# A change to a kernel

A Trainium2 kernel in raw Bass. Each change is traced through the code before it is run; then its result is given, and at the end why.

## The inputs

From the reference program:

~~~python
D_MODEL = 1024
BATCH = 1
SEQ = 256
DEPTH = 1
MEM_LEN = 256
HEAD_DIM = 128
ATTN_HEADS = 6
ATTN_KV_HEADS = 2
ATTN_GROUP = ATTN_HEADS // ATTN_KV_HEADS
WINDOW = 128
BLOCK = 128
ROPE_DIM = HEAD_DIM // 4
ROPE_THETA = 500000.0
LRU_WIDTH = 768
LRU_BLOCKS = 6
LRU_BLOCK_W = LRU_WIDTH // LRU_BLOCKS
CONV_WIDTH = 4
CONV_LEFT = CONV_WIDTH // 2
LRU_C = 8.0
MEM_HEADS = 4
N_BRANCH = 3
PEER_HEADS = 8
PEER_KEYS = 128
PEER_EXPERTS = PEER_KEYS * PEER_KEYS
PEER_QDIM = 256
PEER_HALF = PEER_QDIM // 2
PEER_TOPK = 16
PEER_CHUNK = 128
EPS = 1e-6
NEG_INF = -1e30
ATTN_Q_W = ATTN_HEADS * HEAD_DIM
ATTN_KV_W = ATTN_KV_HEADS * HEAD_DIM
MEM_Q_W = MEM_HEADS * HEAD_DIM
GATE_W = N_BRANCH * D_MODEL
IN_W = ATTN_Q_W + 2 * ATTN_KV_W + 2 * LRU_WIDTH + MEM_Q_W + GATE_W
DEPTH_2 = 2
MIX_WIDTH = 512
N_BRANCH_2 = 4
RET_HEADS = 4
RET_DK = MIX_WIDTH // RET_HEADS
RET_DV = MIX_WIDTH // RET_HEADS
RET_CHUNK = 128
ROPE_BASE = 10000.0
CONV_CH = MIX_WIDTH
CONV_WIDTH_2 = 31
SWA_HEADS = 8
def setup_inputs(seed=0):
    out = dict(first_inputs(seed))
    for name, value in second_inputs(seed + 1).items():
        if name != "x":
            out[name + "_2"] = value
    return out
def setup_inputs(seed=0):
    import zlib
    import numpy as np
    out = dict(_drawn_inputs(seed))
    spreads = {}
    factors = {'attn_sink': 8.0, 'lru_br': 2.734, 'swa_sinks_2': 2.986, 'g_mem': 2.724, 'lru_bi': 2.96}
    for name, (base, spread) in spreads.items():
        noise = np.random.default_rng([zlib.crc32(name.encode()), seed]).standard_normal(out[name].shape)
        drawn = base * np.exp(spread * noise) if base else spread * noise
        out[name] = __import__('jax').numpy.asarray(drawn.astype(out[name].dtype))
    for name, factor in factors.items():
        out[name] = (out[name] * factor).astype(out[name].dtype)
    return out
~~~

## The kernel

This version passes the check below. Parts that the changes do not touch are left out, as marked.

~~~python
import numpy as np
import concourse.bass as bass
from concourse import mybir
ALU = mybir.AluOpType
ACT = mybir.ActivationFunctionType
AXIS_X = mybir.AxisListType.X
F32 = mybir.dt.float32
F32R = mybir.dt.float32r
U32 = mybir.dt.uint32
I32 = mybir.dt.int32
P = 128
TOKENS, D = 256, 1024
TILES = TOKENS // P
KD = D // P
# ... lines 15 to 23 left out
PEER_HEADS, KEYS, TOPK = 8, 128, 16
# ... lines 25 to 34 left out
BRANCH_ORDER = (0, 1, 3, 2)
CONV_STEPS_FIRST = 26
D_FF = 2816
KF = D_FF // P
# ... lines 39 to 41 left out
SKEW = 384
# ... lines 43 to 76 left out
def shape_constants():
# ... lines 78 to 112 left out
    one = np.zeros((P, SKEW), f)
    one[bucket_of(np.maximum(dist, 0))[inside], np.arange(SKEW)[inside]] = 1
# ... lines 115 to 123 left out
STREAM_BANKS, SIDE = 3, 3
RAW_SLOTS, SPLIT_SLOTS = 3, 4
AHEAD = SPLIT_SLOTS - 1
SETS, GROUP = 3, 4
GROUPS = TOKENS // GROUP
# ... lines 129 to 139 left out
def units_gated(r):
    return sum(tokens_gated(j) > 0 for j in range(r + 1))
# ... lines 142 to 145 left out
        self.hi, self.lo = hi, lo
# ... lines 147 to 177 left out
        self.e, self.sem, self.count = engine, k.sem(name), 0
# ... lines 179 to 182 left out
class Kernel:
    def __init__(self, nc, dram, out):
# ... lines 185 to 188 left out
        self.bank = [nc.alloc_psum_tensor(f"stream_bank{i}", [P, 512], F32) for i in range(STREAM_BANKS)]
        self.bank += [nc.alloc_psum_tensor(f"side_bank{i}", [P, 512], F32) for i in range(5)]
        self.free = [self.sem(f"bank_free{i}") for i in range(8)]
        self.uses, self.over, self.bank_of = [0] * 8, {}, {}
# ... lines 193 to 196 left out
    def sem(self, name):
        if name not in self.sems:
            self.sems[name] = self.nc.alloc_semaphore(name)
        return self.sems[name]
    def lo_count(self):
        U = self.place_of
        alone = [(U["peer_v", 0] + AHEAD, U["cg.0", 0] + AHEAD)]
# ... lines 204 to 206 left out
        for n in range(len(self.plan)):
            turns = 2 if U["p_attn", 0] + AHEAD <= n < U["peer_q", 0] + AHEAD else 8
            by = "dve" if n % turns == 0 or any(a <= n < b for a, b in alone) else "pool"
            if U["peer_u", 0] + AHEAD <= n < U["peer_v", 0] + AHEAD:
# ... lines 211 to 214 left out
    def width(self, n):
        return self.plan[n][1].shape[-1]
    def place(self, name, shape, dtype=F32, at=None):
        size = 4 * int(np.prod(shape[1:]))
        size = (size + 31) // 32 * 32
        if at is None:
# ... lines 221 to 229 left out
    def pair(self, name, shape, at=None):
        size = 4 * int(np.prod(shape[1:]))
        hi = self.place(name + "_hi", shape, F32R, at)
        lo = self.place(name + "_lo", shape, F32R, None if at is None else at + size)
        return Pair(hi, lo)
# ... lines 235 to 238 left out
    def small(self, name, n):
        if name not in self.small_at:
            a = self.smalls_used
            self.smalls_used += n
            assert self.smalls_used <= self.smalls.shape[1], name
            self.small_at[name] = a
        a = self.small_at[name]
        return self.smalls[:, a:a + n]
# ... lines 247 to 262 left out
    def mixer_tiles(self, phase):
# ... lines 264 to 266 left out
        self.hT = self.pair("hT", [P, KD, TOKENS])
        self.branch = self.pair("branch", [P, 16, TOKENS])
        self.memT = self.pair("memT", [P, KD, TOKENS], at=self.top - 2 * 16 * 4 * TOKENS)
# ... lines 270 to 277 left out
        at = self.addr(self.gates)
# ... lines 279 to 282 left out
        self.vm = self.place("vm", [P, TILES, MIX])
# ... lines 284 to 287 left out
        self.S = [self.place(f"S{i}", [P, 512]) for i in range(2)]
        self.PT = self.place("PT", [P, 512])
        self.lru_t = self.place("t1", [P, 2, TOKENS])
        self.rope_c, self.rope_s = self.place("rope_c", [P, TOKENS]), self.place("rope_s", [P, TOKENS])
        self.pos_i = self.place("pos_i", [P, TOKENS], I32, at=self.addr(self.lru_b))
        self.ang, self.kk = (self.place(n, [P, TOKENS], at=self.addr(self.lru_i) + 1024 * i)
# ... lines 294 to 299 stand in the diff
        self.h2T = self.pair("h2T", [P, KD, TOKENS])
        self.slot_T = self.place("slot_T", [P, 4, TOKENS])
        x, tail = self.addr(self.X), self.top
        first, second = (x, x + 3072, tail), (x + 1024, x + 4096, x + 6144)
        self.distance = [self.place(f"distance{i}", [P, 2, P], at=first[i]) for i in range(SETS)]
        self.first_hot = [self.place(f"first_hot{i}", [P, 2, P], F32R, at=first[i]) for i in range(SETS)]
# ... lines 306 to 311 stand in the diff
        self.scaled = self.place("scaled", [P, KD, TOKENS], at=ex + 36 * 1024)
        self.inverse_nf = self.place("inverse_nf", [P, TOKENS], at=ex + 44 * 1024)
        self.squares2 = self.place("squares2", [P, TILES, D], at=ex + 60 * 1024)
        self.squares3 = self.place("squares3", [P, TILES, D], at=ex + 52 * 1024)
        at = [ex + TOPK_AT]
# ... lines 317 to 323 left out
        self.sub_keys = in_experts("sub_keys", [P, HP, KEYS])
        self.scores = [in_experts(f"key_scores{t}", [P, HP, KEYS]) for t in range(TILES)]
# ... lines 326 to 336 left out
    def layer_tiles(self, phase):
# ... lines 338 to 340 left out
        at, c = 0, {}
# ... lines 342 to 348 left out
        self.hT2 = self.pair("hT2", [P, KD, TOKENS])
        self.t1, self.t2 = self.place("t1b", [P, 2, TOKENS]), self.place("t2b", [P, 2, TOKENS])
        overlay = self.top
        self.ys = self.pair("ys", [P, 16, TOKENS])
# ... lines 353 to 373 left out
        self.lnb = self.place("gmlp_ln", [P, 2 * MIX], at=self.addr(self.ys.hi) + 12 * 1024)
        self.ws = self.place("gmlp_ws", [P, 4 * P])
        self.bs = self.place("gmlp_bs", [P, 4 * P])
        self.hidden = self.pair("hidden", [P, KF, TOKENS], at=overlay)
        at = self.addr(self.gates2)
        self.XG = self.place("X_gained", [P, TILES, D], at=at + 8192)
        self.sumT = self.pair("sumT", [P, KD, TOKENS], at=at)
# ... lines 381 to 389 left out
class Head:
    def __init__(self, k, kind, h, layer=0):
        self.kind, self.h = kind, h
        if kind == "swa":
# ... lines 394 to 398 left out
            self.segments, self.scale = [(0, 0, P), (1, 0, TOKENS)], SWA_DIM ** -0.5
# ... lines 400 to 407 left out
        else:
            self.place = place = h if kind == "mem" else MEM_HEADS + h
            self.number = place
            self.segments, self.scale = [(t, 0, TOKENS) for t in range(TILES)], HEAD ** -0.5
# ... lines 412 to 421 left out
            else:
                self.q = lambda t: k.qm[:, h, t * P:(t + 1) * P]
                self.k = lambda k0, kn: k.km[:, h, k0:k0 + kn]
                self.v = lambda kt: k.vm[:, kt, h * P:(h + 1) * P]
# ... lines 426 to 428 left out
        self.mx, self.den, self.es = (k.small(f"{n}{place}", 2) for n in ("mx", "den", "es"))
# ... lines 430 to 437 left out
def pe_program(k):
    nc, pe = k.nc, k.nc.tensor
    mm, U, at = nc.tensor.matmul, k.place_of, Rounds(k)
    unit_mm, tm_mm = k.sem("unit_mm"), k.sem("tm_mm")
    rotation, turn, tm_count = [0, 1, 2], [0], [0]
    k.mm_done = {}
    def take(b, label):
        if k.uses[b]:
            pe.wait_ge(k.free[b], k.uses[b])
        k.uses[b] += 1
        k.over[label] = (k.free[b], k.uses[b])
        k.bank_of[label] = b
        return k.bank[b]
    def mm3(out, l, r, start, stop):
        mm(out, l.hi, r.hi, start=start, stop=False)
        mm(out, l.hi, r.lo, start=False, stop=False)
        return mm(out, l.lo, r.hi, start=False, stop=stop)
# ... lines 455 to 458 left out
    def fm_half(key, i, rhs, half, ready):
        n = U[key, i]
        if half == 0:
            unit(n)
            take(rotation[turn[0] % len(rotation)], (key, i))
            turn[0] += 1
        w, bank = Pair(k.unit_hi[n % SPLIT_SLOTS], k.unit_lo[n % SPLIT_SLOTS]), k.bank[k.bank_of[key, i]]
        for c in range(half * KD // 2, (half + 1) * KD // 2):
            pe.wait_ge(*ready(c))
            last = mm3(bank[:, 0:TOKENS], w.at(lambda t: t[:, c * P:(c + 1) * P]), rhs.at(lambda t: t[:, c, :]),
                       c == 0, c == KD - 1)
        if half:
            last.then_inc(unit_mm, 1)
            at.unit = n + 1
    def fm_unit(key, i, rhs, chunks, outs=1, ready=None):
        n = U[key, i]
        w = unit(n)
        bank = take(rotation[turn[0] % len(rotation)], (key, i))
        turn[0] += 1
        for j in range(outs):
            for c in range(chunks):
                if ready is not None:
                    pe.wait_ge(*ready(c))
                a = (j * chunks + c) * P
                last = mm3(bank[:, j * TOKENS:(j + 1) * TOKENS], w.at(lambda t: t[:, a:a + P]),
                           rhs.at(lambda t: t[:, c, :]), c == 0, c == chunks - 1)
        last.then_inc(unit_mm, 1)
        at.unit = n + 1
    def tm_unit(key, i, lhs, first, chunks, width, banks, start, stop, ready=None):
        n = U[key, i]
        w = unit(n)
        wd = min(width, 512)
        ends = [(t, h) for t in range(TILES) for h in range(len(banks[t]))]
        for c in range(chunks):
            if ready is not None:
                pe.wait_ge(*ready(first + c))
            for t, h in ends:
                last = mm3(banks[t][h][:, 0:wd], lhs.at(lambda x: x[:, first + c, t * P:(t + 1) * P]),
                           w.at(lambda x: x[:, c * width + h * wd:c * width + (h + 1) * wd]),
                           start and c == 0, stop and c == chunks - 1)
                if stop and c == chunks - 1:
                    if (t, h) == ends[-1]:
                        k.mm_done[key, i, t, h] = (unit_mm, n + 1)
                    else:
                        last.then_inc(tm_mm, 1)
                        tm_count[0] += 1
                        k.mm_done[key, i, t, h] = (tm_mm, tm_count[0])
        last.then_inc(unit_mm, 1)
        at.unit = n + 1
    def close_banks(key, units, lhs_of, ready_of, banks):
        last_units = range(units - CLOSING, units)
        ends = [(t, h) for t in range(TILES) for h in range(2)]
        for t, h in ends:
            for i in last_units:
                n = U[key, i]
                if (t, h) == ends[0]:
                    pe.wait_ge(*k.lo_ready[n])
                    pe.wait_ge(*ready_of(i))
                s, cols = n % SPLIT_SLOTS, slice(h * 512, (h + 1) * 512)
                last = mm3(banks[t][h][:, :], lhs_of(i).at(lambda x: x[:, t * P:(t + 1) * P]),
                           Pair(k.unit_hi[s][:, cols], k.unit_lo[s][:, cols]), False, i == units - 1)
                if (t, h) == ends[-1]:
                    last.then_inc(unit_mm, 1)
                    k.mm_done[key, i, t, h] = (unit_mm, n + 1)
                elif i == units - 1:
                    last.then_inc(tm_mm, 1)
                    tm_count[0] += 1
                    k.mm_done[key, i, t, h] = (tm_mm, tm_count[0])
        at.unit = U[key, units - 1] + 1
    def keep_warm(name):
        bank = take(SIDE + 4, ("warm", name))
# ... lines 530 to 532 left out
    def norm_turns(x, name, scaled=True):
        for k2 in range(KD // 2):
            bank = take(SIDE + k2, (name, k2))
# ... lines 536 to 547 left out
    def token_rows(name):
        bank = take(SIDE + 4, (name, "rows"))
# ... lines 550 to 553 left out
    def open_units(units, pair, name, turns, ready):
        for key, i in units[0:2]:
            fm_half(key, i, pair, 0, ready)
        for _ in turns:
            pass
        fm_half(*units[2], pair, 0, ready)
        token_rows(name)
        for key, i in units:
# ... lines 562 to 569 stand in the diff
    def head(s, ready):
        bank = take(SIDE + s.place % 2, ("score", s.number))
        for sem, count in ready:
            pe.wait_ge(sem, count)
        for (t, k0, kn), (a, _) in zip(s.segments, s.where):
# ... lines 575 to 580 left out
        bank = take(SIDE + 2, ("turn", s.number))
# ... lines 582 to 588 left out
        bank = take(SIDE + 3, ("head", s.number))
        pe.wait_ge(*k.over["turn", s.number])
# ... lines 591 to 598 left out
    def project_out(key, lhs, ready, turns=iter(())):
        for half in range(2):
            banks = [[take(SIDE + 2 * half + t, (key, half, t))] for t in range(TILES)]
            for u in range(4):
                tm_unit(key, half * 4 + u, lhs, 2 * u, 2, 512, banks, u == 0, u == 3, ready if half == 0 else None)
# ... lines 604 to 612 left out
    def mixer():
# ... lines 614 to 624 left out
        def lru_gates(i):
            for kind in range(2):
                bank = take(SIDE + 4, ("lru", i, kind))
# ... lines 628 to 657 left out
        def rope():
            for c in ROPE_ORDER:
                while not at.reached("qk", c):
                    yield
                bank = take(SIDE + 2 + ROPE_ORDER.index(c) % 2, ("rope", c))
# ... lines 663 to 668 left out
        def attention():
            while not at.reached("qm", MEM_HEADS - 1) or "rope_tables" not in at.stages:
                yield
            yield from pipeline([head(Head(k, "mem", h), [k.over["qm", h], k.over["km", h], k.over["vm", 1]])
# ... lines 673 to 678 left out
        def memory_rows():
            bank = take(SIDE + 4, ("memory_rows",))
# ... lines 681 to 683 left out
            last.then_inc(k.sem("memory_rows"), 1)
        def main():
            for i in range(MEM_HEADS):
                fm_unit("km", i, k.memT, KD, ready=chunks_of("nm") if i == 0 else None)
# ... lines 688 to 694 stand in the diff
            for key, n in MIXER_FM:
                for i in range(n):
                    fm_unit(key, i, k.hT, KD)
                    yield
# ... lines 699 to 703 left out
            for key, n, first, chunks in SPANS:
# ... lines 705 to 710 left out
                part = k.branch.at(lambda t: t[:, first:first + chunks, :])
                outs = 2 if chunks == 4 else 1
                for i in range(KD // outs):
                    fm_unit(key, i, part, chunks, outs)
# ... lines 715 to 719 left out
    def peer():
        for i in range(3, 2 * PEER_HEADS):
            fm_unit("peer_q", i, k.turned_sums, KD)
        def scores(t):
            for b4 in range(4):
                bank = take(SIDE + b4, ("scores", t, b4))
# ... lines 726 to 730 left out
        def turn_slots(t):
            bank = take(SIDE + 4, ("slots", t))
# ... lines 733 to 737 left out
        def spread_gates(g):
            bank = take(SIDE + g % 2, ("gates", g))
            for half in range(2):
                n = 2 * g + half
                first, second = k.first_hot[n % SETS], k.second_hot[n % SETS]
                pe.wait_ge(k.sem("first_hot"), n + 1)
                pe.wait_ge(k.sem("second_hot"), n + 1)
                for j in range(2):
                    out = bank[:, (2 * half + j) * P:(2 * half + j + 1) * P]
                    mm(out, first[:, j, :], second[:, j, 0, :], start=True, stop=False)
                    last = mm(out, first[:, j, :], second[:, j, 1, :], start=False, stop=True)
                last.then_inc(k.sem("gates_mm"), 1)
# ... lines 750 to 752 left out
        for r in range(KEYS):
            fm_unit("peer_u", r, k.h2T, KD, ready=(lambda c: (k.sem("scaled_lo"), c // 2 + 1)) if r == 0 else None)
            if r == 1:
                scores(1)
            if r in SLOTS_TURN:
                turn_slots(SLOTS_TURN.index(r))
# ... lines 759 to 771 stand in the diff
        for _ in norm_turns(k.XG if l == 0 else k.X, name("n1")):
            pass
        def bias_tables():
            for _ in range(BIAS_ROUND):
                yield
            bank = take(SIDE, ("bias",))
# ... lines 778 to 784 left out
        def convolution():
# ... lines 786 to 791 left out
            bank = take(SIDE + 4, (name("conv_stats"),))
# ... lines 793 to 820 left out
        def gating():
            while not at.reached(name("gu"), KM - 1) or name("conv_stats") not in at.stages:
                yield
            for i in range(KM):
                bank = take(SIDE + 4, (name("gating"), i))
# ... lines 826 to 837 left out
        def retention():
            for c in range(8):
# ... lines 840 to 843 left out
                bank = take(SIDE + 2 + (c + 1) % 2, (name("rot"), c))
# ... lines 845 to 853 left out
        def retention_head(h):
            g = RET_HEADS * l + h
            bank = take(SIDE + 2, (name("ret_score"), h))
# ... lines 857 to 862 left out
            bank = take(SIDE + 3, (name("ret_y"), h))
# ... lines 864 to 873 left out
            bank = take(SIDE + 2, (name("ret_turn"), h))
# ... lines 875 to 882 left out
        def swa_square_sum(i):
            yield
            bank = take(SIDE + i % 2, (name("swa_sum"), i))
# ... lines 886 to 961 left out
        turn[0] = STREAM_BANKS
# ... lines 963 to 967 left out
        banks = [[take(SIDE + 2 * t + h, (name("ffn_out"), t, h)) for h in range(2)] for t in range(TILES)]
# ... lines 969 to 976 left out
def act_program(k):
    nc, act = k.nc, k.nc.scalar
    activation, U, at = nc.scalar.activation, k.place_of, Rounds(k)
    unit_mm, own = k.sem("unit_mm"), Own(k, act, "act_own")
    def hi(n):
# ... lines 982 to 985 left out
        if n >= SPLIT_SLOTS:
            act.wait_ge(unit_mm, n - SPLIT_SLOTS + 1)
# ... lines 988 to 991 left out
        at.unit = n + 1
        return n
    def evict(key, i, dst, func=ACT.Copy, **kw):
        n = advance(key, i)
        b = k.bank_of[key, i]
        act.wait_ge(unit_mm, n + 1)
        activation(dst, k.bank[b][:, 0:TOKENS], func, **kw).then_inc(k.free[b], 1)
    def evict_token_major(key, dst, width, func=ACT.Copy):
        for t in range(TILES):
            act.wait_ge(unit_mm, at.unit)
            activation(dst[:, t, :], k.bank[SIDE + t][:, 0:width], func).then_inc(k.free[SIDE + t], 1)
    def norm_squares(name, x, ready, junk):
# ... lines 1004 to 1007 left out
        for (t, h), (sem, count) in ready:
# ... lines 1009 to 1012 left out
    def norm_stats(name, x, ready, junk):
        norm_squares(name, x, ready, junk).then_inc(k.sem("norm_squares"), 1)
        r = k.small(name + "_r", TILES)
        act.wait_ge(k.sem("norm_sums"), STATS[name])
        activation(r, r, ACT.Sqrt, scale=1.0 / D).then_inc(k.sem("norm_roots"), 1)
    def norm_hi(name, gcol, out):
        for k2 in range(KD // 2):
            act.wait_ge(k.sem("norm_turned"), TURNS[name] + k2 + 1)
            for j in range(2):
                c = 2 * k2 + j
                last = activation(out.hi[:, c, :], k.bank[SIDE + k2][:, j * TOKENS:(j + 1) * TOKENS], ACT.Identity,
                                  scale=k.col(gcol, c))
            last.then_inc(k.sem("norm_hi"), 1)
            yield
    def split_hi(dst, src, sem, scale=1.0):
        activation(dst, src, ACT.Copy, scale=scale).then_inc(k.sem(sem), 1)
    def head(s):
# ... lines 1030 to 1033 left out
        src, scale = (k.bank[b], s.scale) if s.bias is None else (s.S, 1.0)
# ... lines 1035 to 1056 left out
        split_hi(s.out.hi, k.bank[SIDE + 3][s.rows, 0:TOKENS], "head_hi")
        yield
    def mixer():
        halves = [(t, h) for t in range(TILES) for h in range(2)]
        act.wait_ge(k.sem("ones_set"), 1)
        activation(k.small("root_t", 1), k.ones[:, 0:1], ACT.Sqrt)
        act.wait_ge(k.sem("landed_base"), 32)
        memory = norm_hi("nm", "g_mem", k.memT)
        hi(0)
        next(memory)
        next(memory)
        hi(1)
        next(memory)
        next(memory)
        hi(2)
        norm_stats("nm", k.m_in, [(th, (k.sem("landed_m_in"), 16)) for th in halves], k.squares)
        hgb, hb, c8, ya = k.small("hgb", 24), k.small("hb", 24), k.small("c8", 12), k.small("ya", 12)
# ... lines 1074 to 1080 left out
        def tables():
# ... lines 1082 to 1089 left out
            activation(ya, ya, ACT.Exp, scale=-1.0).then_inc(k.sem("lam_exp"), 1)
# ... lines 1091 to 1093 left out
        def lru_gates(i):
            j, bank = i % LRU_BATCH, k.bank[SIDE + 4]
            for kind in range(2):
# ... lines 1097 to 1103 left out
                for d in range(2):
                    last = activation(dst[:, j, d, :], bank[:, d * TOKENS:(d + 1) * TOKENS], ACT.Tanh, scale=0.5,
                                      bias=hb[:, kind * 12 + d * 6 + i:kind * 12 + d * 6 + i + 1])
                last.then_inc(k.free[SIDE + 4], 1)
                if kind == 0:
                    act.wait_ge(*k.over["lru", i, 0])
                    for func, to in ((ACT.Tanh, b_), (ACT.Exp, a_)):
                        for d in range(2):
                            c = c8[:, d * 6 + i:d * 6 + i + 1]
                            activation(to[:, j, d, :], a_[:, j, d, :], func, scale=c, bias=c)
                yield
            yield
        def lru():
# ... lines 1117 to 1121 left out
            for half in range(LRU_BLOCKS // LRU_BATCH):
# ... lines 1123 to 1126 left out
                activation(b_[:, :, :, :], b_[:, :, :, :], ACT.Sqrt, scale=-0.25).then_inc(k.sem("lru_roots"), 1)
# ... lines 1128 to 1130 left out
                for i in blocks:
                    yield
                    act.wait_ge(k.sem("lru_gated"), i + 1)
                    split_hi(k.branch.hi[:, 6 + i, :], k.lru_t[:, 0, :], "lru_hi")
# ... lines 1135 to 1142 left out
        def attention():
            while not at.reached("qm", MEM_HEADS - 1) or "rope_tables" not in at.stages:
                yield
            act.wait_ge(unit_mm, U["vm", 3] + 1)
# ... lines 1147 to 1151 left out
        def main():
            for i in range(MEM_HEADS):
                advance("km", i)
                yield
            for u in range(4):
                advance("vm", u)
                yield
# ... lines 1159 to 1166 stand in the diff
                advance("va", u)
                yield
            evict_token_major("va", k.v_a, 256)
            for i in range(LRU_BLOCKS):
                evict("xl", i, k.xl[:, i, CONV_LEFT:CONV_LEFT + TOKENS])
# ... lines 1172 to 1184 left out
            for i in range(24):
                evict("gate", i, k.gates[:, i, :], ACT.Tanh, scale=0.5, bias=hgb[:, i:i + 1])
                yield
            for key, n, first, chunks in SPANS:
                while key not in at.stages:
                    yield
                for i in range(KD // (2 if chunks == 4 else 1)):
                    advance(key, i)
                    if key == "p_lru":
                        act.wait_ge(*k.over[key, i])
                        split_hi(k.hT.hi[:, i, :], k.gates[:, 2 * KD + i, :], "merged_hi", 0.5)
# ... lines 1196 to 1210 left out
    def peer():
        for i in range(2 * PEER_HEADS):
            advance("peer_q", i)
            k2 = i - 4
            if 0 <= k2 < KD // 2:
                pair = slice(2 * k2, 2 * k2 + 2)
                act.wait_ge(*k.over["nf", k2])
                split_hi(k.h2T.hi[:, pair, :], k.scaled[:, pair, :], "scaled_hi")
# ... lines 1219 to 1233 left out
        def first_keys(g, half):
# ... lines 1235 to 1237 left out
            if n >= SETS:
                act.wait_ge(k.sem("gates_mm"), n - SETS + 1)
            away, hot = k.distance[n % SETS], k.first_hot[n % SETS]
            for j in range(tokens):
                t = g * GROUP + 2 * half + j
                last = activation(away[:, j, :], k.iota, ACT.Abs, scale=-1.0, bias=k.slot_T[:, 0, t:t + 1])
            own.then(last)
            activation(hot[:, 0:tokens, :], away[:, 0:tokens, :], ACT.Relu, scale=-1.0, bias=1.0).then_inc(
                k.sem("first_hot"), 1)
        def evict_gated(r):
            b, m = k.bank_of["peer_u", r], tokens_gated(r)
            act.wait_ge(unit_mm, U["peer_u", r] + 1)
            if m:
                if units_gated(r) > 2:
                    act.wait_ge(k.sem("unit_gated"), units_gated(r) - 2)
                last = activation(k.bank[SIDE + 2 + r % 2][:, 0:m], k.bank[b][:, 0:m],
                                  ACT.Gelu_apprx_tanh)
            if m < TOKENS:
                last = activation(k.experts[:, r, m:], k.bank[b][:, m:TOKENS], ACT.Gelu_apprx_tanh)
# ... lines 1257 to 1269 stand in the diff
            groups = groups_built(r)
            for g in groups:
                first_keys(g, 0)
            if r == KEYS - 1:
                expert_hi(0)
# ... lines 1275 to 1283 left out
        expert_hi(1)
        for j in range(KEYS):
            if j + 2 < KEYS:
                expert_hi(j + 2)
            if j <= KEYS - CLOSING:
                advance("peer_v", j)
    def both_norm_stats(name):
        sq, pieces = k.small("nl_sq", 4 * TILES), [(h, t) for t in range(TILES) for h in range(2)]
        activation(k.small(name + "_t", 1), k.ones[:, 0:1], ACT.Sqrt)
        for i, (h, t) in enumerate(pieces):
            cols = slice(h * 512, (h + 1) * 512)
            act.wait_ge(*k.over["peer_v", t, h])
# ... lines 1296 to 1300 left out
        roots = k.small("nl_r", 2 * TILES)
        act.wait_ge(k.sem("norm_sums"), STATS[name])
        activation(roots, roots, ACT.Sqrt, scale=1.0 / D).then_inc(k.sem("norm_roots"), 1)
    def layer(l):
        name = lambda s: f"{s}.{l}"
        if l == 0:
            both_norm_stats(name("n1"))
            key, units = "peer_v", KEYS
        else:
            key, units = f"ffn_out.{l - 1}", KF
            norm_stats(name("n1"), k.X, [((t, h), k.over[key, t, h]) for t in range(TILES) for h in range(2)], k.squares4)
        advance(key, units - 2)
        for _ in norm_hi(name("n1"), name("norm1"), k.hT2):
            pass
        advance(key, units - 1)
# ... lines 1316 to 1320 left out
        def convolution():
# ... lines 1322 to 1340 left out
            for i in range(KM):
                act.wait_ge(k.sem("conv_normed"), KM * l + i + 1)
                own.then(activation(k.cv[:, i, :], k.cv[:, i, :], ACT.Silu, scale=k.col(name("cln_g"), i),
                                    bias=k.col(name("cln_b"), i)))
                split_hi(k.ys.hi[:, 4 + i, :], k.cv[:, i, :], "conv_hi")
                yield
        def gating_norm():
            while not at.reached(name("gv"), 3):
                yield
            for t in range(TILES):
                yield
                ag = k.small(f"gag{t}", 2)
# ... lines 1353 to 1358 left out
        def gating():
            while not at.reached(name("gu"), KM - 1) or name("conv_stats") not in at.stages:
                yield
            for i in range(KM):
                yield
                act.wait_ge(*k.over[name("gating"), i])
                split_hi(k.ys.hi[:, 8 + i, :], k.gu[:, i, :], "gating_hi")
# ... lines 1366 to 1506 left out
def dve_program(k):
    nc, dve, V = k.nc, k.nc.vector, k.nc.vector
    U, at, own = k.place_of, Rounds(k), Own(k, dve, "dve_own")
    unit_mm, unit_hi, unit_lo = k.sem("unit_mm"), k.sem("unit_hi"), k.sem("unit_lo_dve")
# ... lines 1511 to 1521 left out
        at.unit = n + 1
# ... lines 1523 to 1530 left out
    def both_norm_sums(name):
        sq, roots = k.small("nl_sq", 4 * TILES), k.small("nl_r", 2 * TILES)
        one, both = roots[:, 0:TILES], roots[:, TILES:]
# ... lines 1534 to 1559 left out
    def half_lo(dst, src, hi, hi_done, lo_done):
        dve.wait_ge(*hi_done)
        V.scalar_tensor_tensor(dst, src, 0.5, hi, ALU.mult, ALU.subtract).then_inc(k.sem(lo_done), 1)
    def head(s):
        yield
        bank, label, n = k.bank[SIDE + s.place % 2], ("score", s.number), len(s.where)
# ... lines 1566 to 1594 left out
        V.tensor_tensor(s.out.lo, k.bank[SIDE + 3][s.rows, 0:TOKENS], s.out.hi, ALU.subtract).then_inc(k.free[SIDE + 3], 1)
        yield
    def add_out(key, res, turned=iter(())):
# ... lines 1598 to 1618 left out
    def gated_sum(gate, bank, label, outs):
        dve.wait_ge(unit_mm, U[label] + 1)
# ... lines 1621 to 1624 left out
    def mixer():
# ... lines 1626 to 1696 left out
        def lru_scan(i):
# ... lines 1698 to 1711 left out
            V.tensor_tensor(k.branch.lo[:, 6 + i, :], t1[:, 0, :], k.branch.hi[:, 6 + i, :], ALU.subtract).then_inc(
# ... lines 1713 to 1768 left out
        def main():
            rows, i_rms = k.bank[SIDE + 4][:, 0:TOKENS], k.lru_t[:, 0, :]
            for i in range(MEM_HEADS):
# ... lines 1772 to 1776 left out
                for j in ((), (0, 1), (2,), (3,))[i]:
                    b = k.bank_of["km", j]
                    dve.wait_ge(unit_mm, U["km", j] + 1)
# ... lines 1780 to 1797 left out
            for place, (key, n, first, chunks) in enumerate(SPANS):
# ... lines 1799 to 1803 left out
                for i in range(KD // outs):
# ... lines 1805 to 1810 left out
                    else:
                        dve.wait_ge(unit_mm, U[key, i] + 1)
# ... lines 1813 to 1815 left out
                    if key == "p_lru":
                        half_lo(k.hT.lo[:, i, :], total, k.hT.hi[:, i, :], (k.sem("merged_hi"), i + 1), "merged_lo")
# ... lines 1818 to 1832 left out
    def peer():
# ... lines 1834 to 1842 left out
        def scaled_lo(k2):
            pair = slice(2 * k2, 2 * k2 + 2)
            dve.wait_ge(k.sem("scaled_hi"), k2 + 1)
            V.tensor_tensor(k.h2T.lo[:, pair, :], k.scaled[:, pair, :], k.h2T.hi[:, pair, :], ALU.subtract).then_inc(
                k.sem("scaled_lo"), 1)
        for i in range(2 * PEER_HEADS):
            b = k.bank_of["peer_q", i]
            dve.wait_ge(unit_mm, U["peer_q", i] + 1)
# ... lines 1851 to 1902 left out
        def second_keys(g, half):
# ... lines 1904 to 1906 left out
            if n >= SETS:
                dve.wait_ge(k.sem("gates_mm"), n - SETS + 1)
# ... lines 1909 to 1917 left out
        def apply_gates(g, r):
            tokens = slice(g * GROUP, (g + 1) * GROUP)
            gates = k.bank[SIDE + g % 2][:, :].rearrange("p (t j) -> p j t", t=GROUP)
            dve.wait_ge(k.sem("gates_mm"), 2 * g + 2)
            V.tensor_copy(k.experts[:, r:, tokens], gates[:, r:, :])
            dve.wait_ge(*k.over["peer_u", r - 1])
            V.tensor_tensor(k.experts[:, 0:r, tokens], k.experts[:, 0:r, tokens], gates[:, 0:r, :], ALU.mult).then_inc(
                k.free[SIDE + g % 2], 1)
        def gate_unit(r):
# ... lines 1927 to 1929 left out
            row = k.experts[:, r, 0:m]
            dve.wait_ge(*k.over["peer_u", r])
            dve.wait_ge(*k.over["gates", m // GROUP - 1])
            V.tensor_tensor(row, row, k.bank[SIDE + 2 + r % 2][:, 0:m], ALU.mult).then_inc(
# ... lines 1934 to 1940 stand in the diff
            topk(t)
        for t in range(TILES):
            cols = slice(t * P, (t + 1) * P)
            dve.wait_ge(*k.over["slots", t])
            own.then(V.tensor_tensor(k.slot_T[:, 3, cols], k.slot_T[:, 2, cols], k.gate_hi[:, cols], ALU.subtract))
        for r in range(KEYS):
            advance("peer_u", r)
# ... lines 1948 to 1954 left out
        expert_lo(0)
        gate_unit(KEYS - 1)
        expert_lo(1)
        for j in range(KEYS - CLOSING + 1):
            if j + 2 < KEYS:
                expert_lo(j + 2)
            advance("peer_v", j)
        dve.wait_ge(k.sem("landed_x_back"), 16 * 2 * TILES)
        dve.wait_ge(k.sem("landed_g_final"), 16)
        for t in range(TILES):
            for h in range(2):
                cols = slice(h * 512, (h + 1) * 512)
                dve.wait_ge(*k.mm_done["peer_v", KEYS - 1, t, h])
                V.tensor_tensor(k.X[:, t, cols], k.bank[SIDE + 2 * t + h][:, :], k.X[:, t, cols], ALU.add).then_inc(
                    k.free[SIDE + 2 * t + h], 1)
                dve.wait_ge(*k.over["peer_v", t, h])
                V.tensor_tensor(k.XG[:, t, cols], k.X[:, t, cols], k.g_final[:, cols], ALU.mult).then_inc(
                    k.sem("x_gained"), 1)
    def layer(l):
        name = lambda s: f"{s}.{l}"
        key, units = ("peer_v", KEYS) if l == 0 else (f"ffn_out.{l - 1}", KF)
        norm_diag(name("n1"))
        advance(key, units - 2)
        for _ in norm_lo(name("n1"), name("norm1"), k.hT2):
            pass
        advance(key, units - 1)
        if l == 0:
            r = k.small("nl_r", 2 * TILES)
# ... lines 1983 to 1998 left out
        def convolution():
# ... lines 2000 to 2032 left out
            for i in range(KM):
# ... lines 2034 to 2037 left out
                V.tensor_tensor(k.ys.lo[:, 4 + i, :], u, k.ys.hi[:, 4 + i, :], ALU.subtract).then_inc(k.sem("conv_lo"), 1)
        def gating_norm():
            while not at.reached(name("gv"), 3):
                yield
            for t in range(TILES):
                v, n = k.gv[:, t, :], TILES * l + t + 1
                st, ag = k.small(f"gst{t}", 6), k.small(f"gag{t}", 2)
# ... lines 2045 to 2056 left out
        def gating():
            while not at.reached(name("gu"), KM - 1) or name("conv_stats") not in at.stages:
                yield
            for i in range(KM):
# ... lines 2061 to 2067 left out
                V.tensor_tensor(k.ys.lo[:, 8 + i, :], u, k.ys.hi[:, 8 + i, :], ALU.subtract).then_inc(k.sem("gating_lo"), 1)
# ... lines 2069 to 2088 left out
        def retention_head(h):
# ... lines 2090 to 2131 left out
            V.tensor_tensor(k.ys.lo[:, h, :], ga, k.ys.hi[:, h, :], ALU.subtract).then_inc(k.sem("ret_lo"), 1)
# ... lines 2133 to 2169 left out
        def main():
# ... lines 2171 to 2173 left out
            for i in range(KM):
# ... lines 2175 to 2177 left out
                dve.wait_ge(unit_mm, n + 1)
                V.scalar_tensor_tensor(cu, k.cv[:, i, :], 1.0, k.bank[k.bank_of[label]][:, 0:TOKENS], ALU.add,
                                       ALU.mult).then_inc(k.free[k.bank_of[label]], 1)
# ... lines 2181 to 2191 left out
            for place, n in enumerate(BRANCH_ORDER):
# ... lines 2193 to 2196 left out
                for i in range(KD // 2):
# ... lines 2198 to 2200 left out
                    b = k.bank_of[label]
                    product = k.bank[b][:, :].rearrange("p (a t) -> p a t", a=2)
                    first = BRANCH_ORDER[0] * KD + 2 * i
                    total = k.gates2[:, first:first + 2, :]
                    if place == 0:
                        gated_sum(gate, k.bank[b], label, 2)
                    else:
                        dve.wait_ge(unit_mm, U[label] + 1)
# ... lines 2209 to 2211 left out
                    if place == BRANCHES2 - 1:
                        half_lo(k.hT2.lo[:, 2 * i:2 * i + 2, :], total, k.hT2.hi[:, 2 * i:2 * i + 2, :],
# ... lines 2214 to 2237 left out
        def hidden_lo(i):
            dve.wait_ge(k.sem("hidden_hi"), KF * l + i + 1)
            V.tensor_tensor(k.hidden.lo[:, i, :], k.t2[:, i % 2, :], k.hidden.hi[:, i, :], ALU.subtract).then_inc(
                k.sem("hidden_lo"), 1)
        for i in range(KF):
            g, u, gt, up = k.t1[:, i % 2, :], k.t2[:, i % 2, :], (name("gt"), i), (name("up"), i)
            dve.wait_ge(unit_mm, U[gt] + 1)
            V.tensor_tensor(g, k.bank[k.bank_of[gt]][:, 0:TOKENS], inverse, ALU.mult).then_inc(k.free[k.bank_of[gt]], 1)
# ... lines 2246 to 2248 left out
            dve.wait_ge(unit_mm, U[up] + 1)
            V.tensor_tensor(u, k.bank[k.bank_of[up]][:, 0:TOKENS], inverse, ALU.mult).then_inc(k.free[k.bank_of[up]], 1)
# ... lines 2251 to 2262 left out
def pool_program(k):
    nc, pool, G = k.nc, k.nc.gpsimd, k.nc.gpsimd
    U, at, own = k.place_of, Rounds(k), Own(k, pool, "pool_own")
    def lo(n):
        if n >= len(k.plan) or k.lo_engine[n] != "pool":
            return
        w, s = k.width(n), n % SPLIT_SLOTS
# ... lines 2270 to 2278 left out
        at.unit = n + 1
    def units(*keys):
        for key, n in keys:
# ... lines 2282 to 2284 left out
    def mixer():
# ... lines 2286 to 2304 left out
        def tables():
            yield from steps(10)
            ya, yb, c8 = k.small("ya", 12), k.small("yb", 12), k.small("c8", 12)
            z, z2, terms = k.small("z", 12), k.small("z2", 12), 9
            pool.wait_ge(k.sem("lam_inverse"), 1)
            own.then(G.tensor_tensor(z, ya, z, ALU.mult))
            own.then(G.tensor_tensor(z2, z, z, ALU.mult))
            own.then(G.tensor_scalar(c8, z2, 1.0 / (2 * terms + 1), 1.0 / (2 * terms - 1), ALU.mult, ALU.add))
# ... lines 2313 to 2319 stand in the diff
            own.then(G.tensor_tensor(c8, c8, yb, ALU.add))
            G.tensor_scalar(c8, c8, -LRU_C / 2, None, ALU.mult).then_inc(k.sem("rates"), 1)
        at.run(units(("km", 4), ("vm", 4), ("va", 2), *MIXER_FM, ("gate", 24), ("p_mem", KD // 2), ("p_attn", KD),
                     ("p_lru", KD)), [tables(), rope()])
        for _ in units(("w_out", 8)):
            pass
    def peer():
        for _ in units(("peer_q", 2 * PEER_HEADS), ("peer_u", KEYS)):
            pass
        for _ in units(("peer_v", KEYS)):
            pass
    def layer(l):
# ... lines 2332 to 2370 left out
        at.run(units((name("cg"), 4), (name("ca"), 4), (name("rqk"), 8), (name("rv"), 4), (name("ga"), 4),
# ... lines 2372 to 2376 left out
        for _ in units((name("w_out"), 8)):
# ... lines 2378 to 2381 left out
        for _ in units((name("ffn_out"), KF)):
# ... lines 2383 to 2387 left out
def sp_program(k):
    nc, sp, a, U = k.nc, k.nc.sync, k.dram, k.place_of
    dma = nc.sync.dma_start
    def load(n):
        if n >= RAW_SLOTS:
            sp.wait_ge(*k.lo_ready[n - RAW_SLOTS])
        dma(k.raw[n % RAW_SLOTS][:, 0:k.width(n)], k.plan[n][1]).then_inc(k.sem(f"landed_raw{n % RAW_SLOTS}"), 16)
# ... lines 2395 to 2421 left out
    sp.wait_ge(k.sem("pv"), HEADS_MIXER)
    fetch(k.x_res[:, :, :], a["x"], "landed_x_res")
    load_until(U["peer_q", 0] + 6)
    sp.wait_ge(k.sem("norm_turned"), TURNS["nf"] + KD // 2)
    sp.wait_ge(k.sem("norm_hi"), TURNS["nf"] + KD // 2)
    fetch(k.sub_keys[:, :, :], a["sub_keys"].rearrange("p (a k) -> p a k", a=2 * PEER_HEADS), "landed_sub_keys")
    x_scratch = nc.dram_tensor("x_scratch", [P, TILES, D], F32, kind="Internal").ap()
    pieces = [(t, slice(h * 512, (h + 1) * 512)) for t in range(TILES) for h in range(2)]
    sp.wait_ge(k.sem("norm_squares"), STATS["nf"])
    for i, (t, cols) in enumerate(pieces):
        load_until(U["peer_u", 0] + 8 + i)
        fetch(x_scratch[:, t, cols], k.X[:, t, cols], "landed_x_out")
# ... lines 2434 to 2439 stand in the diff
    load_until(U["peer_v", 0] + 10)
    sp.wait_ge(k.sem("unit_mm"), U["peer_u", KEYS - 1] + 1)
    fetch(k.g_final[:, :], a["g_final"], "landed_g_final")
    load_until(U["cg.0", 0] + 6)
    sp.wait_ge(k.sem("x_gained"), 4)
# ... lines 2445 to 2451 left out
    sp.wait_ge(*k.over[("bias",)])
    fetch(scratch, k.bias_rows[0:SWA_HEADS, :], "landed_bias_rows")
    load_until(U["cg.0", 0] + 23)
    sp.wait_ge(k.sem("landed_bias_rows"), 16)
    skewed = bass.AP(tensor=scratch.tensor, offset=scratch.offset + 1, ap=[[1, P], [SKEW, SWA_HEADS], [1, 2 * P]])
    fetch(k.bias[:, :, :], skewed, "landed_bias")
    for l in range(1, LAYERS):
        load_until(U[f"cg.{l}", 0] + 6)
        for t in range(TILES):
            for h in range(2):
                sp.wait_ge(*k.over[f"ffn_out.{l - 1}", t, h])
# ... lines 2463 to 2465 left out
    for t in range(TILES):
        for h in range(2):
            cols = slice(h * 512, (h + 1) * 512)
            sp.wait_ge(*k.over[last, t, h])
            dma(k.out[:, t, cols], k.X[:, t, cols]).then_inc(k.sem("written"), 16)
    sp.wait_ge(k.sem("written"), 16 * 2 * TILES)
SOURCES = (
    ("km", "w_km", 4), ("vm", "w_vm", 4), ("va", "w_va", 2), ("xl", "w_xl", 6), ("qm", "w_qm", 4),
    ("qk", "w_qk", 8), ("gl", "w_gl", 6), ("gate", "w_gate", 24))
def stream_plan(a):
# ... lines 2476 to 2480 left out
    for key, array, n in SOURCES:
# ... lines 2482 to 2486 left out
    add("peer_u", "peer_u")
    add("peer_v", "peer_v")
    for l in range(LAYERS):
        for key in ("cg", "ca", "rqk", "rv", "ga", "gv", "sk", "sq", "sv", "gu", "gate"):
# ... lines 2491 to 2507 left out
def lay_out(inp):
# ... lines 2509 to 2521 left out
    cut = lambda i, j=None: w[:, o[i]:o[i + 1 if j is None else j]]
# ... lines 2523 to 2533 left out
    d["sub_keys"] = np.ascontiguousarray(n["peer_sub_keys"][0].reshape(16, KEYS, P).transpose(2, 0, 1).reshape(P, -1))
    d["peer_u"] = np.ascontiguousarray(
        n["peer_u"][0].reshape(KEYS, KEYS, KD, P).transpose(1, 3, 2, 0).reshape(KEYS, P, KD * KEYS))
    d["peer_v"] = np.ascontiguousarray(n["peer_v"][0].reshape(KEYS, KEYS, D).transpose(1, 0, 2))
# ... lines 2538 to 2590 left out
~~~

## The check

Each version is built for the chip and then run in the instruction-level simulator with its race detector on. The run must end, and the outputs must be finite and agree with the reference within bounds. A version can fail by a data race, a semaphore race, a deadlock, NaN or inf, wrong values, a read of memory that it has not written, or a refusal by the build. The simulator fills memory that was never written with NaN and refuses most reads of bytes that still belong to an earlier tile.

## Change 1, to the kernel above

~~~diff
--- before.py
+++ after.py
@@ -294,6 +294,8 @@
                              for i, n in enumerate(("ang", "kk")))
         self.rope_tmp = self.place("rope_tmp", [P, TOKENS])
         self.x_res = self.place("x_res", [P, TILES, D], at=self.addr(self.qk))
+    def expert_pair(self, j):
+        return self.epair[j % 3] if j else self.first_pair
     def peer_tiles(self, phase):
         self.top = phase
         self.experts = self.place("experts", [P, KEYS, TOKENS])
@@ -306,6 +308,7 @@
         self.second_hot = [self.place(f"second_hot{i}", [P, 2, 2, P], F32R, at=second[i]) for i in range(SETS)]
         hot = self.addr(self.h2T.hi)
         self.epair = [self.pair(f"expert_pair{i}", [P, TOKENS], at=hot + i * 2048) for i in range(3)]
+        self.first_pair = self.pair("first_expert_pair", [P, TOKENS], at=x)
         self.g_final = self.place("g_final", [P, D], at=hot + 8192)
         ex = self.addr(self.experts)
         self.turned_sums = self.pair("turned_sums", [P, KD, TOKENS], at=ex + 20 * 1024)
@@ -562,8 +565,12 @@
             fm_half(key, i, pair, 1, ready)
     def chunks_of(name):
         return lambda c: k.over[name, c // 2]
-    def token_major(key, units, chunks, width, lhs, ready=None):
-        banks = [[take(SIDE + t, (key, t))] for t in range(TILES)]
+    def token_major(key, units, chunks, width, lhs, ready=None, in_stream=False):
+        if in_stream:
+            banks = [[take(rotation[(turn[0] + t) % len(rotation)], (key, t))] for t in range(TILES)]
+            turn[0] += TILES
+        else:
+            banks = [[take(SIDE + t, (key, t))] for t in range(TILES)]
         for u in range(units):
             tm_unit(key, u, lhs, u * chunks, chunks, width, banks, u == 0, u == units - 1, ready)
             yield
@@ -688,7 +695,7 @@
                 if i == 1:
                     memory_rows()
                 yield
-            yield from token_major("vm", 4, 2, 512, k.memT)
+            yield from token_major("vm", 4, 2, 512, k.memT, in_stream=True)
             while "inputs_read" not in at.stages:
                 yield
             yield from token_major("va", 2, 4, 256, k.hT, chunks_of("nx"))
@@ -759,13 +766,12 @@
             for g in groups_built(r - 1):
                 spread_gates(g)
         banks = [[take(SIDE + 2 * t + h, ("peer_v", t, h)) for h in range(2)] for t in range(TILES)]
-        pe.wait_ge(k.sem("unit_gated"), units_gated(KEYS - 1))
         for j in range(KEYS - CLOSING):
-            ep = k.epair[j % 3]
+            ep = k.expert_pair(j)
             pe.wait_ge(k.sem("expert_lo"), j + 1)
             one = ep.at(lambda x: x[:, :].unsqueeze(1))
             tm_unit("peer_v", j, one, 0, 1, 1024, banks, j == 0, False)
-        close_banks("peer_v", KEYS, lambda j: k.epair[j % 3], lambda j: (k.sem("expert_lo"), j + 1), banks)
+        close_banks("peer_v", KEYS, k.expert_pair, lambda j: (k.sem("expert_lo"), j + 1), banks)
     def layer(l):
         name = lambda s: f"{s}.{l}"
         keep_warm(name("n1"))
@@ -1159,8 +1165,9 @@
             act.wait_ge(k.sem("norm_diag"), STATS["nm"])
             for t in range(TILES):
                 act.wait_ge(unit_mm, at.unit)
-                activation(k.vm[:, t, :], k.bank[SIDE + t][:, 0:512], ACT.Identity,
-                           scale=k.small("nm_r", TILES)[:, t:t + 1]).then_inc(k.free[SIDE + t], 1)
+                b = k.bank_of["vm", t]
+                activation(k.vm[:, t, :], k.bank[b][:, 0:512], ACT.Identity,
+                           scale=k.small("nm_r", TILES)[:, t:t + 1]).then_inc(k.free[b], 1)
             while "inputs_read" not in at.stages:
                 yield
             for u in range(2):
@@ -1257,13 +1264,14 @@
             last.then_inc(k.free[b], 1)
         def expert_hi(j):
             if j == 0:
-                act.wait_ge(unit_mm, U["peer_u", KEYS - 1] + 1)
+                act.wait_ge(k.sem("gates_mm"), 2 * GROUPS)
                 act.wait_ge(*k.over["gates", GROUPS - 1])
             if j == 1:
+                act.wait_ge(unit_mm, U["peer_u", KEYS - 1] + 1)
                 act.wait_ge(k.sem("unit_gated"), units_gated(KEYS - 1))
             if j >= 3:
                 act.wait_ge(unit_mm, U["peer_v", j - 3] + 1)
-            split_hi(k.epair[j % 3].hi[:, :], k.experts[:, j, :], "expert_hi")
+            split_hi(k.expert_pair(j).hi[:, :], k.experts[:, j, :], "expert_hi")
         score_rows(0)
         for r in range(KEYS):
             advance("peer_u", r)
@@ -1934,7 +1942,7 @@
                 k.sem("unit_gated"), 1)
         def expert_lo(j):
             dve.wait_ge(k.sem("expert_hi"), j + 1)
-            ep = k.epair[j % 3]
+            ep = k.expert_pair(j)
             V.tensor_tensor(ep.lo[:, :], k.experts[:, j, :], ep.hi[:, :], ALU.subtract).then_inc(k.sem("expert_lo"), 1)
         V.tensor_copy(iota, k.iota)
         for t in range(TILES):
@@ -2313,7 +2321,7 @@
             for i in range(terms - 2, -1, -1):
                 own.then(G.tensor_tensor(c8, c8, z2, ALU.mult))
                 own.then(G.tensor_scalar(c8, c8, 1.0 / (2 * i + 1), None, ALU.add))
-                if i % 3 == 0:
+                if i % 2 == 0:
                     yield
             own.then(G.tensor_tensor(c8, c8, z, ALU.mult))
             own.then(G.tensor_scalar(c8, c8, 2.0, None, ALU.mult))
@@ -2434,6 +2442,7 @@
     load_until(U["peer_v", 0] + 4)
     sp.wait_ge(k.sem("gates_mm"), 2 * GROUPS)
     sp.wait_ge(k.sem("landed_x_out"), 16 * 2 * TILES)
+    sp.wait_ge(k.sem("unit_mm"), U["peer_v", 0] + 1)
     for i, (t, cols) in enumerate(pieces):
         load_until(U["peer_v", 0] + 4 + i)
         fetch(k.X[:, t, cols], x_scratch[:, t, cols], "landed_x_back")
~~~

### Trace

1. Hunks in order.
- `expert_pair(j)`: pair 0 is `first_pair`, the others `epair[j % 3]`.
- `first_pair` is placed at `x`, [P, TOKENS], hi and lo.
- `token_major` gains `in_stream`, which takes rotation banks.
- "vm" uses `in_stream=True`.
- The PE drops `pe.wait_ge(k.sem("unit_gated"), units_gated(KEYS - 1))` before peer_v; the lhs becomes `expert_pair`.
- ACT evicts vm from `bank_of["vm", t]`.
- `expert_hi`: j == 0 waits on `gates_mm`; the last peer_u wait moves to j == 1.
- `expert_lo` uses `expert_pair`.
- Pool `tables` yields at `i % 2`.
- SP adds a wait on `unit_mm` before reloading X.

2. `first_pair` bytes. One plane is 256 x 4 = 1024 bytes, so hi is x..x+1024 and lo is x+1024..x+2048. `first_hot[0]` ([P,2,P], 1024 bytes) is at x, and `second_hot[0]` ([P,2,2,P], 2048 bytes) at x+1024..x+3072. Can expert 0 overwrite one-hots still being read? `spread_gates` reads them and increments `gates_mm` once per half: GROUPS = 64, so 128 in all. `expert_hi(0)` waits for `2 * GROUPS` = 128, and `expert_lo(0)` waits for `expert_hi` >= 1. All one-hot readers are finished by then. That closes.

3. Contents of row 0. `expert_hi(0)` still waits on `k.over["gates", GROUPS - 1]`, incremented by the final multiply of `apply_gates(63, r)`, which covers rows 0:r. Earlier groups precede it on the same DVE queue. Does the new `gates_mm` wait add a cycle? The gates release already requires group 63's matmuls, since `apply_gates` waits on `2 * g + 2` = 128. It adds none.

4. Pairs 1 and 2. `epair` overlays h2T, which peer_u reads. `expert_hi(1)` waits for the last peer_u unit and for `unit_gated`; `expert_hi(2)` follows it on ACT. For j = 3 the pair is `epair[0]`, never used before, and the wait is on unit 0. For j = 4, `epair[1]` was used by unit 1, and the wait is on unit 1. The reuse holds.

5. X reload. `x_back` writes over `first_pair`. PE unit 0 reads both planes, and its end is `unit_mm` at `U["peer_v", 0] + 1`, which SP now awaits. Could SP block PE? `load_until(U["peer_v", 0] + 4)` has already issued unit 0's weights. No cycle appears.

6. vm banks. The four km units use turns 0..3, so vm takes rotation entries 4 % 3 = 1 and 5 % 3 = 2, then `turn` is 6. `take` waits on the free counts of km 1 and km 2, which the DVE evicts. ACT reads `k.bank_of["vm", t]` and increments the same bank's `free`. The next rotation user is xl 0 on bank 0, km 3's bank, and xl 1 must wait on vm's release. `[P, 512]` fits the bank exactly. The attention readiness `k.over["vm", 1]` names the new bank and count, and ACT finishes t = 0 before t = 1. This hunk closes.

7. Pool yields. With terms = 9, i runs 7..0. Formerly yields fell at 6, 3, 0; now at 6, 4, 2, 0. The instructions and the `rates` increment are unchanged; one step moves a round later, among dozens of unit rounds. Nothing printed makes this a cycle.

8. The removed PE wait. What did it guard? The gated peer_u rows use a second bank: ACT writes `k.bank[SIDE + 2 + r % 2][:, 0:m]` in `evict_gated`, and the DVE reads it in `gate_unit`: `V.tensor_tensor(row, row, k.bank[SIDE + 2 + r % 2][:, 0:m], ALU.mult)`, then increments `unit_gated`. Neither access goes through `take` or increments `free` of that side bank. For r = 127 the bank is SIDE + 3.

9. PE peer_v banks are `SIDE + 2 * t + h`: (0,0) is SIDE, (0,1) SIDE+1, (1,0) SIDE+2 and (1,1) SIDE+3. `take` for SIDE+3 waits only on earlier takes: the last printed phase user is `("scores", t, 3)`, issued by r = 1; gates use SIDE and SIDE+1, slots SIDE+4. So `free` says nothing of `gate_unit(127)`.

10. Does another wait replace it? For j = 0 the PE waits on the unit's weights and on `expert_lo` >= 1. The DVE order is:
`expert_lo(0)`
`gate_unit(KEYS - 1)`
`expert_lo(1)`
So the increment to 1 comes before `gate_unit(127)` begins. The `unit_gated` wait in `expert_hi` sits under j == 1 and binds only unit 1 and later. Does the weights' lo half order it? `peer_v` 0's split is prepared AHEAD = 3 units early, around peer_u 125 in the round loop, also ahead of `gate_unit(127)`.

11. By hand: PE finishes peer_u 127 and increments `unit_mm`. ACT's evict then fills SIDE+3 with Gelu values, and the DVE multiplies from it. Meanwhile `expert_lo` may be 1, so PE issues unit 0: SIDE, SIDE+1, SIDE+2, then SIDE+3 with start=True. Its writes have no edge to the DVE read of SIDE+3, nor, if the evict of 127 follows `expert_hi(0)`, to ACT's write. The exact place of that evict is in lines left out, but the DVE read comes after the increment in any case. m: `tokens_gated` is hidden, but all groups are applied before `expert_hi(0)` may pass, and the final `units_gated(KEYS - 1)` wait and `gate_unit(KEYS - 1)` show row 127 is gated.

12. The Trainium skill's PSUM page says two engines on one bank and quadrant collide with no arbitration, and that such accesses need a semaphore by bank. Columns 0:512 from PE overlap 0:m read by the DVE on all 128 partitions, so this is both a same-bytes race and a bank conflict. Row 126 on SIDE+2 is read earlier on the DVE if its `gate_unit` is in the loop; those lines are left out.

13. Weighing: the overlays, moved waits, vm banks and reload all close. The dropped `unit_gated` wait leaves PE's first write of SIDE+3 unordered with `gate_unit(127)`. Wrong values could follow, but the unordered pair exists on every schedule and the race detector should report it first.

Verdict before the run: it fails with a data race (chance of passing: 5 in 100).

### Result

The version failed with a data race.

~~~text
PsumBankConflict: PSUM bank conflict (core 0): Activation WRITE(side_bank3) and the earlier PE WRITE(side_bank3) both use PSUM bank 6, partitions 0-31, and nothing orders them: the earlier instruction is PE instruction #6010 and engine Activation is only synchronized with PE instructions through #5998.
Prior Instruction I-7190 :  PE Matmult out=[dt.float32@side_bank3_set:[[512, 128], [1, 512]]] in=[dt.float32r@unit_hi2_12_60_set+512:[[1024, 128], [1, 512]], dt.float32r@first_expert_pair_lo_72_120_set+128:[[256, 128], [1, 128]]] start_tensor_calc=False stop_tensor_calc=False tile_size=(128, 128) tile_position=(0, 0)  update:S[unit_mm]++1
Current Instruction I-19227 : ACT Activation wait:S[unit_gated]>=69 out=[dt.float32@side_bank3_set:[[512, 128], [1, 256]]] in=[dt.float32@stream_bank1_set:[[512, 128], [1, 256]], 0, 1, 0] func=ActivationFunctionType.Gelu_apprx_tanh  update:S[bank_free1]++1
~~~

## Trying a fix

Step 11 found it: `side_bank3` is SIDE+3, bank 6; ACT's Gelu write (wait 69 of 71) is unordered with PE #6010, unit 0's last matmul. The dropped `unit_gated` wait caused it. The gated rows use only banks SIDE+2 and SIDE+3, so unit 0 waits before (1, 0).

~~~diff
--- before.py
+++ after.py
@@ -488,5 +488,5 @@
         last.then_inc(unit_mm, 1)
         at.unit = n + 1
-    def tm_unit(key, i, lhs, first, chunks, width, banks, start, stop, ready=None):
+    def tm_unit(key, i, lhs, first, chunks, width, banks, start, stop, ready=None, upper=None):
         n = U[key, i]
         w = unit(n)
@@ -497,4 +497,6 @@
                 pe.wait_ge(*ready(first + c))
             for t, h in ends:
+                if upper is not None and (t, h) == (1, 0):
+                    pe.wait_ge(*upper)
                 last = mm3(banks[t][h][:, 0:wd], lhs.at(lambda x: x[:, first + c, t * P:(t + 1) * P]),
                            w.at(lambda x: x[:, c * width + h * wd:c * width + (h + 1) * wd]),
@@ -771,5 +773,6 @@
             pe.wait_ge(k.sem("expert_lo"), j + 1)
             one = ep.at(lambda x: x[:, :].unsqueeze(1))
-            tm_unit("peer_v", j, one, 0, 1, 1024, banks, j == 0, False)
+            tm_unit("peer_v", j, one, 0, 1, 1024, banks, j == 0, False,
+                    upper=(k.sem("unit_gated"), units_gated(KEYS - 1)) if j == 0 else None)
         close_banks("peer_v", KEYS, k.expert_pair, lambda j: (k.sem("expert_lo"), j + 1), banks)
     def layer(l):
~~~

The full `unit_gated` count follows every Gelu write and DVE read of SIDE+2 and SIDE+3, so PE's first write there is ordered after both. SIDE and SIDE+1 are covered by `take`. The DVE reaches `gate_unit(KEYS - 1)` after `expert_lo(0)` without needing unit 0 finished, so no cycle appears. The remaining risk is a fault in the overlay or the X reload that this conflict hid. Chance of passing: 90 in 100.

The patched version passed the check.

The run confirms that waiting for the full `unit_gated` count inside unit 0 removes the reported conflict; the patched version was not run on a chip. The wait is a real edge, so it cures the fault. It gives up overlap for SIDE + 2 and SIDE + 3 in unit 0; SIDE and SIDE + 1 keep their early start. The try's "69 of 71" guesses that the write is row 127's. No run tested the other hunks alone.

## Why change 1 failed

When other engines use a bank outside `take`, the engine that next writes it must be ordered after those uses, by a wait of its own or through a chain of waits, at the latest before the first such write. For SIDE + 3 that wait was the deleted `pe.wait_ge(k.sem("unit_gated"), units_gated(KEYS - 1))`, ahead of all peer_v matmuls. On a chip, the Trainium skill's PSUM page says two engines on one bank and quadrant at once raise `PSUM_COLLISION`, with wrong or dropped data; if the accesses overlapped there (not run), the harm is real. Without overlap the missing edge can still do harm: an ACT write that lands after unit 0's matmuls replaces their products with Gelu values, and the later matmuls add to those.

The trace in hindsight. Steps 8 to 11 decided it. The message names the ACT write of the side bank, the pair that step 11 held as conditional, rather than the DVE read; both lack the same edge, and the result settles that ACT's write is unordered with unit 0.

Step 7's "one step moves a round later" is too few: the work for i = 3, 1 and 0 and the closing instructions up to `rates` each move one round later, in unchanged order. Step 10's "around peer_u 125 in the round loop" rests on left-out lines. Step 6's "`take` waits on the free counts of km 1 and km 2, which the DVE evicts" leans on partly left-out DVE lines. The patched version keeps the other hunks, so the check accepts them together.

To carry over. When a wait is removed ahead of accumulation banks, list every user of each bank that bypasses the bank's own release count, and check that a remaining wait on the writing engine covers the last of them.
